# A change to a kernel

A Trainium2 kernel in raw Bass. Each change is traced through the code before it is run; then its result is given, and at the end why.

## The inputs

From the reference program:

~~~python
D_MODEL = 1024
BATCH = 1
SEQ = 512
DEPTH = 2
GRID_W = 64
CTX_LEN = 256
EPS = 1e-6
N_MOD = 6
F32 = jnp.float32
SSD_HEADS = 8
SSD_HEAD_DIM = 64
SSD_INNER = SSD_HEADS * SSD_HEAD_DIM
SSD_GROUPS = 2
SSD_STATE = 64
SSD_CONV_W = 3
SSD_CHUNK = 128
SSD_CONV_DIM = SSD_INNER + 2 * SSD_GROUPS * SSD_STATE
DIFF_HEADS = 4
DIFF_QK_DIM = 32
DIFF_V_DIM = 2 * DIFF_QK_DIM
DIFF_INNER = DIFF_HEADS * DIFF_V_DIM
MLA_HEADS = 4
MLA_Q_LORA = 192
MLA_KV_LORA = 128
MLA_NOPE = 64
MLA_ROPE = 32
MLA_V = 64
MLA_INNER = MLA_HEADS * MLA_V
MIX_WIDTH = SSD_INNER + DIFF_INNER + MLA_INNER
SSD_COLS = 2 * SSD_INNER + 2 * SSD_GROUPS * SSD_STATE + 2 * SSD_HEADS
DIFF_COLS = 3 * DIFF_HEADS * DIFF_V_DIM
MLA_COLS = MLA_Q_LORA + MLA_KV_LORA + MLA_ROPE
IN_COLS = SSD_COLS + DIFF_COLS + MLA_COLS
N_EXPERTS = 16
EC_CAPACITY = 2
EXPERT_FF = 1024
ROPE_BASE = 10000.0
Q_BLOCK = 128
kernel_name = 'hybrid_ssd_diffattn_mla_ecmoe_dit'
~~~

The reference program's inputs, by name, type and shape:

~~~text
x: float32 [1, 512, 1024]
c: float32 [1, 1024]
ctx: float32 [1, 256, 1024]
c_ctx: float32 [1024]
ada_w: float32 [2, 1024, 6144]
ada_b: float32 [2, 6144]
norm_mix_pre: float32 [2, 1024]
norm_mix_post: float32 [2, 1024]
norm_ffn_pre: float32 [2, 1024]
norm_ffn_post: float32 [2, 1024]
w_in: float32 [2, 1024, 2416]
ssd_conv_w: float32 [2, 3, 768]
ssd_conv_b: float32 [2, 768]
ssd_a_log: float32 [2, 2, 8]
ssd_dt_bias: float32 [2, 2, 8]
ssd_d: float32 [2, 8]
ssd_norm: float32 [2, 512]
diff_lam_q1: float32 [2, 32]
diff_lam_k1: float32 [2, 32]
diff_lam_q2: float32 [2, 32]
diff_lam_k2: float32 [2, 32]
diff_subln: float32 [2, 64]
mla_q_norm: float32 [2, 192]
mla_w_q_up: float32 [2, 192, 384]
mla_kv_norm: float32 [2, 128]
mla_w_kv_up: float32 [2, 128, 512]
w_out: float32 [2, 1024, 1024]
router_w: float32 [2, 1024, 16]
router_b: float32 [2, 16]
w_gate: float32 [2, 16, 1024, 1024]
w_up: float32 [2, 16, 1024, 1024]
w_down: float32 [2, 16, 1024, 1024]
~~~

## The kernel

This version passes the check below. Parts that the changes do not touch are left out, as marked.

~~~python
import itertools
import math
from contextlib import ExitStack
import numpy as np
import concourse.bass as bass
from concourse import mybir
ALU = mybir.AluOpType
ACT = mybir.ActivationFunctionType
F32 = mybir.dt.float32
U32 = mybir.dt.uint32
AX_X = mybir.AxisListType.X
P = 128
# ... lines 13 to 33 left out
NE, FF = 16, 1024
# ... lines 35 to 42 left out
XRING = [RING + EXTRA] * (DEPTH - 1) + [len(LAST_HOMES)]
SILU_AT = 6
K_ID, K_TRU, K_TRL, K_ROT, K_ONE = (i * P for i in range(5))
K_COS = 5 * P
K_SIN = K_COS + SEQ
K_EPS = K_SIN + SEQ
# ... lines 49 to 54 left out
K_END = K_SEL + NE
# ... lines 56 to 115 left out
def job_plan():
    at, n = {}, 0
    for l in range(DEPTH):
        q = len(query_tiles(l))
        first = [("hc", 2), ("kc", 1), ("vc", 1), ("lc", 1), ("hl", 4)] if l else [("par", 1), ("ada0", 4), ("h", NT)]
        for name, c in [*first,
# ... lines 122 to 125 left out
                        ("gm", streams(l)), ("rb", 2), ("tail", 3 * q + 3 * (q == NT)), ("lg", 1),
# ... lines 127 to 136 left out
def diff_jobs(n):
    order = [("score", 0, 0), ("score", 0, 1), ("block", 0, 0)] + [("latents", 0, 0)] * (n == DH * NT)
    order += [("score", 1, 0), ("score", 1, 1)]
    for u in range(n):
        order += [("score", u + 2, m) for m in range(2)] * (u + 2 < n) + [("turn", u, 0)]
# ... lines 142 to 151 left out
def pair_jobs(n):
    order = [("score", 0), ("block", 0), ("score", 1)]
    for u in range(2 * n):
        order += [("score", u + 2)] * (u + 2 < 2 * n) + [("turn", u)]
# ... lines 156 to 180 left out
def tail_job(base, n, kind, i):
    order, early = [("mix", 0)], n == NT
    for c in range(n):
        order += [("mix", c + 1)] * (c + 1 < n) + [("ctx", 0), ("ctx", 1)] * (early and c == 4) + [("out", c)]
        order += [("turn", c - 1)] * (c >= 1) + [("ctx", 2)] * (early and c == 4)
    order.append(("turn", n - 1))
# ... lines 187 to 200 left out
def completed(c, q):
    step = {t: [q.index(t)] for t in q}
    for _, n, t in chunks():
# ... lines 204 to 233 left out
class Slots:
# ... lines 235 to 242 left out
    def filled(self, j, turn=0):
        return self.s_full[j % NSLOT], turn + (j // NSLOT + 1)
    def freed(self, j, turn=0):
        return self.s_free[j % NSLOT], turn + (j // NSLOT + 1)
    def empty(self, j, turn=0):
        return (self.s_free[j % NSLOT], turn + j // NSLOT) if j >= NSLOT else self.first
# ... lines 249 to 257 left out
def build(nc, T, out):
    JOB = JOBS
    with ExitStack() as ctx:
# ... lines 261 to 266 left out
        K = sb("const", K_END)
# ... lines 268 to 295 left out
        J = Slots(ps, [sem(f"ps_full{i}") for i in range(NSLOT)], [sem(f"ps_free{i}") for i in range(NSLOT)],
                  (s_load, 16 * N_FIRST))
# ... lines 298 to 300 left out
        S = {n: sem(n) for n in [
            "aff_ctx", "gates_ctx", "rows_ctx", "choice_turned", "gate_used", "sums_full",
            "silu_ready", "mod_rows", "xn_ready", "h_by_dve", "h_by_act", "lam_dots", "lam_exps", "qk_roped", "late_keys0", "late_keys1", "mla_filled", "mla_copied",
            "negmax", "prob_ready", "o_ss", "o_rstd", "lat_ss", "lat_rstd", "lat_scaled", "kr_ready", "kr_all",
            "q_roped", "conv_mid", "xbc_ready", "dt_exp", "dt_w", "dt_ln", "neg_a", "la_ready",
            "dt_neg", "turned_cums", "spread_cums", "decayed",
# ... lines 307 to 319 left out
        def kc(c, n=P):
            return K[:, c:c + n]
        ident, ones, eps = kc(K_ID), kc(K_ONE), K[:, K_EPS:K_EPS + 1]
# ... lines 323 to 418 left out
        def last_sums(t):
            return expert_banks(DEPTH - 1)[(0, 3, 2, 1)[t - CT]][:, :]
        def expert_banks(l):
            return [J.tile(JOB[l, "lg"] + i) for i in range(NSLOT)]
# ... lines 423 to 436 left out
        def expert_block(l, n):
            b, turn = n % XRING[l], n // XRING[l] + 1
            if l == DEPTH - 1:
                b = LAST_HOMES[b]
            if b in range(RING):
                return [(0, 4, ring[b][:, :])], ring_full[b], 16 * (block_base(l) // RING + PRE_BLOCKS // RING + turn)
            if l < DEPTH - 1:
                pieces = extra_homes[b - RING]
                return pieces, extra_full[b - RING], 16 * len(pieces) * (l * expert_turns(0, b) + turn)
            return last_homes[b], last_full[b], 16 * len(last_homes[b]) * turn
# ... lines 447 to 491 left out
        def _(sp):
            def load(dst, src, signal):
                sp.dma_start(dst, src).then_inc(signal, 16)
            def block_used(l, b):
# ... lines 496 to 507 left out
                if b >= 18:
                    j = tail_job(JOB[l, "tail"], n, "out", n - 1)
# ... lines 510 to 515 left out
            for l in range(DEPTH):
# ... lines 517 to 527 left out
                for b in [*range(10), 11, 10, 12, 13, 15, 14, *range(16, PRE_BLOCKS)]:
                    src = srcs[b]
                    if l == 0 and b == 0:
                        load(K[:, :], T["const"][:, 0:K_END], s_load)
# ... lines 532 to 545 left out
                for n, (w, e, b) in enumerate(BLOCKS[l]):
# ... lines 547 to 565 left out
                    pieces, full, _ = expert_block(l, n)
# ... lines 567 to 574 left out
        def _(pool):
# ... lines 576 to 608 left out
            for l in range(DEPTH):
# ... lines 610 to 627 left out
                def spread_cums(i):
# ... lines 629 to 631 left out
                    pool.tensor_tensor(CS, CR[:, q[i] * P:(q[i] + 1) * P].unsqueeze(1).to_broadcast([P, HPG, P]),
                                       K[:, K_SEG:K_SEG + HPG].unsqueeze(2).to_broadcast([P, HPG, P]),
# ... lines 634 to 705 left out
        def _(act):
# ... lines 707 to 710 left out
            def phase():
                act.activation(dummy[0:1, 1:2], K[0:1, 0:1], ACT.Copy).then_inc(act_ph, 1)
# ... lines 713 to 794 left out
            for l in range(DEPTH):
# ... lines 796 to 821 left out
                def map_exps(u):
                    nk = n_keys(q[u % nq])
                    if u >= 2:
                        act.wait_ge(*J.filled(unit("turn", u - 2)))
# ... lines 826 to 840 left out
                for u in range(nu):
# ... lines 842 to 846 left out
                    copy_out(PT_d[u % 2][:, 0:nk], J.tile(unit("turn", u))[:, 0:nk], unit("turn", u))
# ... lines 848 to 895 left out
                def turned_probs(u):
# ... lines 897 to 899 left out
                    copy_out(PT_m[u % 4][:, 0:nk], J.tile(pair("turn", u))[:, 0:nk], pair("turn", u))
                def exponentials(u):
                    nk, j, c = n_keys(q[u // 2 % nq]), pair("score", u), u % 3
                    if u >= 3:
                        act.wait_ge(*J.filled(pair("turn", u - 3)))
# ... lines 905 to 944 left out
                act.activation(CR, J.tile(jb("acT"))[:, 0:TOK], ACT.Identity, bias=K[:, K_SEG + 4:K_SEG + 5],
                               scale=K[:, K_SEG + 5:K_SEG + 6]).then_inc(*J.free(jb("acT")))
                act.wait_ge(*J.filled(jb("acT") + 1))
                act.activation(CL, J.tile(jb("acT") + 1)[:, 0:TOK], ACT.Identity, bias=K[:, K_SEG + 5:K_SEG + 6],
                               scale=K[:, K_SEG + 6:K_SEG + 7]).then_inc(*J.free(jb("acT") + 1))
                act.wait_ge(*J.freed(jb("acT")))
                act.activation(dummy[0:1, 2:3], K[0:1, 0:1], ACT.Copy).then_inc(S["turned_cums"], 1)
# ... lines 952 to 1014 left out
                for s in range(2):
                    ins = act.activation(rdiag[0:NE, s * NE:(s + 1) * NE], K[0:NE, K_ID:K_ID + NE], ACT.Copy,
                                         scale=rbias[0:NE, s:s + 1])
                ins.then_inc(S["bias_spread"], 1)
                def tail(kind, i):
                    return tail_job(jb("tail"), nq, kind, i)
# ... lines 1021 to 1025 left out
                def logits_out(i):
                    act.wait_ge(S["routed"], stored(l) - nq + i + 1)
                    act.activation(lgT[:, q[i] * P:(q[i] + 1) * P], J.tile(tail("turn", i))[:, 0:P], ACT.Copy)\
                        .then_inc(*J.free(tail("turn", i)))
# ... lines 1030 to 1034 left out
                for i, t in enumerate(q):
# ... lines 1036 to 1039 left out
                    j = tail("out", i)
# ... lines 1041 to 1056 left out
                n0, px = l * NE, expert_banks(l)
                def hidden(e):
                    if ctx_on:
# ... lines 1060 to 1062 left out
                        act.activation(sg_c[64:P, :], px[1][0:64, 0:512], ACT.Silu).then_inc(S["silu_ctx"], 1)
# ... lines 1064 to 1066 left out
                    act.activation(hid_l, px[0][:, 0:512], ACT.Silu).then_inc(S["silu_lat"], 1)
                def weighted(e):
# ... lines 1069 to 1071 left out
                    act.activation(y_l[e % 2], px[1][:, 512:1024], ACT.Copy, scale=row_gate[:, e:e + 1]).then_inc(S["y_lat"], 1)
# ... lines 1073 to 1076 left out
                for e in range(NE):
# ... lines 1078 to 1085 left out
                    act.activation(hT_l[0], px[2][:, 512:1024], ACT.Copy).then_inc(S["hidT_lat"], 1)
                if not ctx_on:
                    act.wait_ge(*J.filled(jb("gf")))
                    for hf in range(2):
                        ins = act.activation(GBf[l][0][:, hf * 512:(hf + 1) * 512], px[1 + hf][:, 0:512], ACT.Copy)
# ... lines 1091 to 1149 left out
        def _(dve):
# ... lines 1151 to 1193 left out
            for l in range(DEPTH):
# ... lines 1195 to 1336 left out
                TT(mrope_t[R, :], lat, K[R, K_COS:K_COS + SEQ], ALU.mult).then_inc(dve_step, 1)
                dve.wait_ge(*v.next(dve_step))
                dve.wait_ge(*J.filled(j))
                TT(lat, J.tile(j)[R, 0:SEQ], K[R, K_SIN:K_SIN + SEQ], ALU.mult).then_inc(*J.free(j))
# ... lines 1341 to 1482 left out
                def diagonal(s):
                    TT(diag[s], ident.unsqueeze(1).to_broadcast([P, KD, P]),
# ... lines 1485 to 1547 left out
                def tail(kind, i):
                    return tail_job(jb("tail"), nq, kind, i)
# ... lines 1550 to 1555 left out
                def normed_out(i):
                    dve.wait_ge(*J.filled(tail("turn", i)))
                    if i >= 2:
                        dve.wait_ge(S["routed"], stored(l) - nq + i - 1)
                    dve.tensor_copy(fT[i % 2], J.tile(tail("turn", i))[:, :]).then_inc(S["ft_ready"], 1)
                def mixed_out(i):
                    j = tail("mix", i)
                    dve.wait_ge(*J.filled(j))
                    if i >= 2:
                        dve.wait_ge(*J.filled(tail("out", i - 2)))
                    TT(mixT[i % 2][:, 0:6, :], view(J.tile(j)[:, 0:6 * P], k=6),
                       fac[:, 0:6].unsqueeze(2).to_broadcast([P, 6, P]), ALU.mult).then_inc(*J.free(j))
                n0, px = l * NE, expert_banks(l)
# ... lines 1569 to 1577 left out
                def modulated_lat(x):
                    modulated_rows(x, xl[x % 2], px[3][:, 0:512], CAP_L, 2, 0, "lat_turned", "lat_mod")
                def modulated_ctx(x):
                    modulated_rows(x, xc[x % 2], px[3][:, 512:768], CAP_C, 4, 1, "rows_turned", "rows_mod")
# ... lines 1582 to 1609 left out
                def context_affinities():
                    j = tail("ctx", 0)
# ... lines 1612 to 1618 left out
                def context_choice():
                    j, lanes = tail("ctx", 1), slice(0, NE)
# ... lines 1621 to 1629 left out
                def context_rows():
                    j = tail("ctx", 2)
# ... lines 1632 to 1635 left out
                    dve.scalar_tensor_tensor(rows[:, 2 * NE:3 * NE], slots[:, 128:128 + NE], 4.0,
                                             K[:, K_ROW + 2:K_ROW + 3].to_broadcast([P, NE]), ALU.mult, ALU.add)\
# ... lines 1638 to 1642 left out
                for i, t in enumerate(q):
                    j = tail("out", i)
# ... lines 1645 to 1687 left out
                dve.scalar_tensor_tensor(two, slots[:, 0:128].rearrange("p (a n) -> p a n", n=64)[:, :, 0:NE], 2.0,
                                         K[:, K_ROW:K_ROW + 2].unsqueeze(2).to_broadcast([P, 2, NE]), ALU.mult, ALU.add)
# ... lines 1690 to 1699 left out
                def weighted(e):
# ... lines 1701 to 1703 left out
                    dve.tensor_scalar(y_c[e % 2], px[2][:, 0:256], row_gate[:, NE + e:NE + e + 1], None,
                                      ALU.mult).then_inc(S["y_ctx"], 1)
                def hidden_ctx(e):
                    dve.wait_ge(S["silu_ctx"], n0 + e + 1)
                    TT(hid_c[64:P, :], sg_c[64:P, :], px[1][64:P, 0:512], ALU.mult).then_inc(S["hid_ctx"], 1)
                def hidden_ctx_out(e):
                    dve.wait_ge(S["hid_ctx_turned"], n0 + e + 1)
                    dve.tensor_copy(hT_c[e % 2], px[3][:, 768:1024]).then_inc(S["hidT_ctx"], 1)
# ... lines 1712 to 1719 left out
                for e in range(NE):
                    if ctx_on and e == NE - 1:
                        for s in (1, 0):
                            TT(diagf[s], ident.unsqueeze(1).to_broadcast([P, KD, P]),
# ... lines 1724 to 1726 left out
                    if not ctx_on and e == NE - 1:
# ... lines 1728 to 1731 left out
                        TT(last_diag, ident.unsqueeze(1).to_broadcast([P, KD, P]),
                           cGf[:, :, 0].unsqueeze(2).to_broadcast([P, KD, P]), ALU.mult).then_inc(S["diag_ready"], 1)
                    dve.wait_ge(S["silu_lat"], n0 + e + 1)
                    TT(hid_l, hid_l, px[0][:, 512:1024], ALU.mult).then_inc(S["hid_lat"], 1)
# ... lines 1736 to 1794 left out
        def _(pe):
# ... lines 1796 to 1801 left out
            def arrived(j, turn=0):
                pe.wait_ge(ring_full[j % RING], turn + (j // RING + 1) * 16)
# ... lines 1804 to 1822 left out
            def turn_tile(j, src, n=KD):
                pe.wait_ge(*J.empty(j))
                o = J.tile(j)
                for k in range(n):
                    ins = pe.transpose(o[:, k * P:(k + 1) * P], src(k), ident)
# ... lines 1828 to 1864 left out
            def parameters_turned(l):
                j = JOB[l, "par"]
                pe.wait_ge(*J.empty(j))
                pe.transpose(J.tile(j)[:, 0:P], pack[:, l * P:(l + 1) * P], ident).then_inc(*J.fill(j))
# ... lines 1869 to 1883 left out
            def context_rows_of_layer(j):
                for t in range(CT):
                    next_rows_ready(t)
                    for k in range(KD):
# ... lines 1888 to 1891 left out
                        ins = pe.transpose(J.tile(j + b)[:, at:at + P], Fa[:, t, k * P:(k + 1) * P], ident)
                        if t == CT - 1 and k % 4 == 3:
                            ins.then_inc(*J.fill(j + b))
            def latent_rows_of_layer(j):
                for b in range(4):
                    pe.wait_ge(*J.empty(j + b))
                    for i in range(2):
                        k = 2 * b + i
                        for t in range(CT, NT):
# ... lines 1901 to 1903 left out
                            ins = pe.transpose(J.tile(j + b)[:, at:at + P], Fa[:, t, k * P:(k + 1) * P], ident)
# ... lines 1905 to 1921 left out
            for l in range(DEPTH):
# ... lines 1923 to 1971 left out
                def diff_values(u):
                    h, j, n = u // nq, unit("value", u), n_keys(q[u % nq]) // P
                    pe.wait_ge(*J.freed(unit("turn", u)))
# ... lines 1975 to 1996 left out
                for u in range(nu):
# ... lines 1998 to 2000 left out
                    turn_tile(unit("turn", u), lambda k: PD[u % 2][0][:, k * P:(k + 1) * P], n_keys(q[u % nq]) // P)
# ... lines 2002 to 2007 left out
                def turned_latent(i, n):
# ... lines 2009 to 2015 left out
                    ins = pe.transpose(J.tile(j)[0:m, 512 * b + P * s:512 * b + P * s + P], MT[i][:, b, c0:c0 + m], ident)
# ... lines 2017 to 2049 left out
                mm(J.tile(j)[R, 0:SEQ], K[R, K_ROT + MN:K_ROT + MQK], KT[R, 0, CTX:TOK], start=True, stop=True)\
# ... lines 2051 to 2089 left out
                def pair_values(i):
                    n, j = n_keys(q[i % nq]) // P, pair("value", i)
                    for u in (2 * i, 2 * i + 1):
                        pe.wait_ge(*J.freed(pair("turn", u)))
# ... lines 2094 to 2103 left out
                for u in range(2 * np_):
# ... lines 2105 to 2107 left out
                    turn_tile(pair("turn", u), lambda k: PM[u % 3][:, k * P:(k + 1) * P], n_keys(q[u // 2 % nq]) // P)
# ... lines 2109 to 2130 left out
                for at, j in ((8 - HPG, jb("acT")), (8, jb("acT") + 1)):
# ... lines 2132 to 2135 left out
                    for t in range(NT):
                        for g in range(4):
# ... lines 2138 to 2141 left out
                            if not last:
                                ins = mm(o[32 * g:32 * g + 32, t * P:(t + 1) * P], NLD[:, c - 8:c + 24], ident,
# ... lines 2144 to 2156 left out
                pe.transpose(J.tile(j)[:, 512:640], ident, ident).then_inc(*J.fill(j))
                pe.wait_ge(*w_.next(S["xbc_ready"], CONV_T))
                pe.wait_ge(*w_.next(S["cb_dots"]))
                for t in range(NT):
                    pe.wait_ge(*J.empty(jb("xT") + t))
                    if t in q:
                        mm(J.tile(jb("xT") + t)[:, 640:XC], BC[:, t * P:(t + 1) * P], K[:, K_GRP:K_GRP + SG],
# ... lines 2164 to 2252 left out
                pe.wait_ge(S["rec_out"], r0 + 2 * NT)
                pe.wait_ge(S["z_out"], z0 + nq - 1)
                for s in range(streams(l)):
                    gate_rows(jb("gm") + s, diag[s])
                phase(4)
                wr = view(wrt[:, l * KD * NE:(l + 1) * KD * NE], k=KD)
                j = jb("rb")
                pe.wait_ge(*J.empty(j))
                for k in range(KD):
                    mm(J.tile(j)[0:NE, 0:2], wr[:, k, :], mod3[:, 24 + k, :], start=k == 0, stop=False)
                mm(J.tile(j)[0:NE, 0:2], row_l[l][0:1, B_RB:B_RB + NE], ones[0:1, 0:2], start=False, stop=True)\
                    .then_inc(*J.fill(j))
                wo = [arrived(wb + 18), arrived(wb + 19)]
                def tail(kind, i):
                    return tail_job(jb("tail"), nq, kind, i)
                def mixed(i):
                    turn_tile(tail("mix", i),
                              lambda k: Y[:, q[i], k * P:(k + 1) * P] if k < 4 else matt[:, q[i], (k - 4) * P:(k - 3) * P], 6)
                def turned(i):
                    pe.wait_ge(S["x_ready"], 2 * (stored(l) - nq) + i + 1)
                    turn_tile(tail("turn", i), lambda k: Xt(q[i])[:, k * P:(k + 1) * P])
                def route(i):
                    if i == 0:
                        pe.wait_ge(*w_.next(S["wr_scaled"], 2 * streams(l)))
                    pe.wait_ge(S["ft_ready"], stored(l) - nq + i + 1)
                    s = 1 if q[i] < CT else 0
                    for k in range(KD):
                        r = 32 * (k % 4)
                        ins = mm(J.tile(tail("turn", i))[r:r + 32, 0:P], wrs[s][:, k * 32:(k + 1) * 32],
                                 fT[i % 2][:, k * P:(k + 1) * P], start=k < 4, stop=k >= 4)
                    ins.then_inc(S["routed"], 1)
                def out_half(i, hf):
                    o = J.tile(tail("out", i))
                    for k in range(KD):
                        mix = mixT[i % 2][:, k, :] if k < 6 else mlaT[:, k - 6, q[i] * P:(q[i] + 1) * P]
                        ins = mm(o[:, hf * 512:(hf + 1) * 512], mix, wo[hf][:, k, :], start=k == 0, stop=k == KD - 1)
                    return ins
                def logits(i, o, c):
                    t = q[i]
                    pe.wait_ge(*J.freed(tail("turn", i)))
                    return mm(o[:, c:c + NE], lgT[:, t * P:(t + 1) * P], K[:, K_SEL:K_SEL + NE],
                              start=True, stop=True)
                def context_logits():
                    j = tail("ctx", 0)
                    pe.wait_ge(*J.empty(j))
                    for i in range(CT):
                        ins = logits(i, J.tile(j), expert_column(q[i]))
                    ins.then_inc(*J.fill(j))
                def context_affinities_turned():
                    j = tail("ctx", 1)
                    pe.wait_ge(*w_.next(S["aff_ctx"]))
                    pe.wait_ge(*J.empty(j))
                    for t in range(CT):
                        c = expert_column(t)
                        ins = pe.transpose(J.tile(j)[0:NE, t * P:(t + 1) * P], ex[:, c:c + NE], ident)
                    ins.then_inc(*J.fill(j))
                def context_slots_turned():
                    j, lanes = tail("ctx", 2), slice(0, NE)
                    pe.wait_ge(*w_.next(S["gates_ctx"]))
                    pe.wait_ge(*J.empty(j))
                    for i, c in enumerate((2, 5)):
                        ins = pe.transpose(J.tile(j)[:, 64 * i:64 * i + NE], slotr[lanes, c * P:(c + 1) * P],
                                           K[lanes, K_ID:K_ID + NE])
                    ins.then_inc(*J.fill(j))
                j = jb("rb") + 1
                pe.wait_ge(*J.empty(j))
                pe.wait_ge(*w_.next(S["bias_spread"]))
                mm(J.tile(j)[:, 0:2 * NE], ones[0:NE, :], rdiag[0:NE, :], start=True, stop=True).then_inc(*J.fill(j))
                mixed(0)
                for i in range(nq):
                    if i + 1 < nq:
                        mixed(i + 1)
                    pe.wait_ge(*J.freed(tail("mix", i)))
                    j = tail("out", i)
                    pe.wait_ge(*J.empty(j))
                    out_half(i, 0)
                    if i:
                        turned(i - 1)
                    if ctx_on and i >= 3:
                        (context_logits, context_affinities_turned, context_slots_turned)[i - 3]()
# ... lines 2333 to 2347 stand in the diff
                        ins = pe.transpose(lg[0:2 * NE, 256 + half * P:256 + (half + 1) * P],
                                           ex[:, half * 48:half * 48 + 2 * NE], ident)
                    ins.then_inc(S["choice_turned"], 1)
                def slots_turned():
                    pe.wait_ge(*w_.next(S["topk_ready"]))
                    pe.wait_ge(*w_.next(S["gates_spread"]))
                    for c in (0, 1, 3, 4):
                        ins = pe.transpose(lg[:, 640 + c * 48:640 + c * 48 + 2 * NE], slotr[0:2 * NE, c * P:(c + 1) * P],
                                           K[0:2 * NE, K_ID:K_ID + 2 * NE])
                    ins.then_inc(S["choice_turned"], 1)
                def block(n):
                    pieces, full, value = expert_block(l, n)
                    pe.wait_ge(full, value)
                    return [buf[:, k * D:(k + 1) * D] for k0, k1, buf in pieces for k in range(k1 - k0)]
                def latent_rows_turned(x):
                    pe.wait_ge(got_lat[x % 2], 16 * ((n0 + x) // 2 + 1))
                    if x:
                        pe.wait_ge(S["lat_mod"], n0 + x)
                    for c in range(4):
                        ins = pe.transpose(px[3][:, c * P:(c + 1) * P], got_l[x % 2][:, c * P:(c + 1) * P], ident)
                    ins.then_inc(S["lat_turned"], 1)
                def context_rows_turned(x):
                    pe.wait_ge(got_ctx[x % 2], 16 * ((n0 + x) // 2 + 1))
                    if x:
                        pe.wait_ge(S["rows_mod"], n0 + x)
                        pe.wait_ge(S["hidT_ctx"], n0 + max(x - 1, 1))
                    for c in range(2):
                        ins = pe.transpose(px[3][:, 512 + c * P:512 + (c + 1) * P], got_c[x % 2][:, c * P:(c + 1) * P],
                                           ident)
                    ins.then_inc(S["rows_turned"], 1)
                def rows_turned(x):
                    latent_rows_turned(x)
                    if ctx_on:
                        context_rows_turned(x)
                def context_gate_up(e, b, gate, up, cs=range(4)):
                    for c in cs:
                        at = (c % 2) * P + (2 * b + c // 2) * CAP_C
                        for i, (w, hf) in enumerate(((gate, 0), (gate, 1), (up, 0), (up, 1))):
                            ins = mm(px[1][32 * i:32 * i + 32, 0:512], xc[e % 2][:, at:at + CAP_C],
                                     w[c][:, hf * 512:hf * 512 + 512], start=b + c == 0, stop=b * c == 3)
                    return ins
                def context_hidden_turned(e):
                    pe.wait_ge(S["hid_ctx"], n0 + e + 1)
                    pe.wait_ge(S["rows_mod"], n0 + (min(e + 2, NE) if e else 1))
                    for c in range(4):
                        ins = pe.transpose(px[3][:, 768 + c * 64:832 + c * 64], hid_c[64:P, c * P:(c + 1) * P],
                                           K[64:P, K_ID + 64:K_ID + P])
                    ins.then_inc(S["hid_ctx_turned"], 1)
                def context_down(e, b, w):
                    for c in range(4):
                        at = c * 64 + b * CAP_C
                        for i in range(4):
                            ins = mm(px[2][32 * i:32 * i + 32, 0:256], hT_c[e % 2][:, at:at + CAP_C],
                                     w[c][:, i * 256:(i + 1) * 256], start=b + c == 0, stop=b * c == 3)
                    return ins
                def gate_up(e, n):
                    pe.wait_ge(S["lat_mod"], n0 + e + 1)
                    if e:
                        pe.wait_ge(S["silu_lat"], n0 + e)
                        pe.wait_ge(S["hid_lat"], n0 + e)
                        if ctx_on:
                            pe.wait_ge(S["hid_ctx"], n0 + e)
                    both = ctx_on and e > 0
                    def lat(b, w, col):
                        for c in range(4):
                            at = c * P + b * CAP_L
                            for hf in range(2):
                                ins = mm(px[0][hf * 64:hf * 64 + 64, col:col + 512], xl[e % 2][:, at:at + CAP_L],
                                         w[c][:, hf * 512:hf * 512 + 512], start=b + c == 0, stop=b * c == 3)
                        return ins
                    gate, up = block(n), block(n + 1)
                    ins = lat(0, gate, 0)
                    if e == 0:
                        ins.then_inc(S["gate_used"], 1)
                    ins = lat(0, up, 512)
                    if e == 0:
                        latent_rows_turned(1)
                    if both and e > 1:
                        pe.wait_ge(S["rows_mod"], n0 + e + 1)
                        ins = context_gate_up(e, 0, gate, up)
                    ins.then_inc(S["blocks_used"], 1)
                    gate, up = block(n + 2), block(n + 3)
                    if both:
                        context_gate_up(e, 1, gate, up).then_inc(S["gu_ctx"], 1)
                    ins = lat(1, gate, 0)
                    if e == 0 and gates_alone(l) > 1:
                        ins.then_inc(S["gate_used"], 1)
                    lat(1, up, 512).then_inc(S["gu_lat"], 1)
                def hidden_turned(e, with_context=True):
                    if ctx_on and e and with_context:
                        context_hidden_turned(e)
                    pe.wait_ge(S["hid_lat"], n0 + e + 1)
                    for c in range(4):
                        ins = pe.transpose(px[2][:, 512 + c * P:512 + (c + 1) * P], hid_l[:, c * P:(c + 1) * P], ident)
                    ins.then_inc(S["hid_turned"], 1)
                def latent_down(b, w):
                    for c in range(4):
                        at = c * P + b * CAP_L
                        for hf in range(2):
                            ins = mm(px[1][hf * 64:hf * 64 + 64, 512:1024], hT_l[0][:, at:at + CAP_L],
                                     w[c][:, hf * 512:hf * 512 + 512], start=b + c == 0, stop=b * c == 3)
                    return ins
                def latent_down_ready(e):
                    pe.wait_ge(S["hidT_lat"], n0 + e + 1)
                    if e:
                        pe.wait_ge(S["y_lat"], n0 + e)
                def context_down_ready(e):
                    pe.wait_ge(S["hidT_ctx"], n0 + e + 1)
                    if e:
                        pe.wait_ge(S["y_ctx"], n0 + e)
                def down(e, n):
                    latent_down_ready(e)
                    if ctx_on:
                        context_down_ready(e)
                    w = block(n)
                    ins = latent_down(0, w)
                    if ctx_on and e:
                        ins = context_down(e, 0, w)
                    ins.then_inc(S["blocks_used"], 1)
                    w = block(n + 1)
                    if ctx_on and e:
                        context_down(e, 1, w).then_inc(S["down_ctx"], 1)
                    latent_down(1, w).then_inc(S["down_lat"], 1)
                def last_downs():
                    n = BLOCKS[l].index((2, NE - 2, 0))
                    context_hidden_turned(NE - 1)
                    context_down_ready(NE - 2)
                    w = [block(n), block(n + 1)]
                    context_down(NE - 2, 0, w[0])
                    context_down(NE - 2, 1, w[1]).then_inc(S["down_ctx"], 1)
                    latent_down_ready(NE - 2)
                    latent_down(0, w[0]).then_inc(S["blocks_used"], 1)
                    context_down_ready(NE - 1)
                    x = [block(n + 2), block(n + 3)]
                    context_down(NE - 1, 0, x[0])
                    context_down(NE - 1, 1, x[1]).then_inc(S["down_ctx"], 1)
                    latent_down(1, w[1]).then_inc(S["down_lat"], 1)
                    hidden_turned(NE - 1, with_context=False)
                    gate_rows(last_gate_job(l, 1), diagf[1])
                    parameters_turned(l + 1)
                    latent_down_ready(NE - 1)
                    latent_down(0, x[0]).then_inc(S["blocks_used"], 1)
# ... lines 2490 to 2495 stand in the diff
                    gate, up = block(0), block(1)
# ... lines 2497 to 2507 stand in the diff
                    pe.wait_ge(*J.freed(tail("turn", nq - 2)))
                    context_rows_turned(1)
                    for b in range(2):
                        ins = context_down(0, b, block(4 + b))
                    ins.then_inc(S["down_ctx"], 1)
                latent_rows_turned(0)
                def last_gate_rows():
                    pe.wait_ge(*w_.next(S["diag_ready"]))
                    for hf in range(2):
                        ins = mm(px[1 + hf][:, 0:512], ones, last_diag[:, 4 * hf:4 * hf + 4, :].rearrange("p k n -> p (k n)"),
                                 start=True, stop=True)
                    ins.then_inc(*J.fill(jb("gf")))
                def last_sums_up(i, t):
                    o, no = last_sums(t), last_hits[:, i * P:(i + 1) * P]
                    pe.wait_ge(sum_loaded[t], 16)
                    for hf in range(2):
                        mm(o[:, hf * 512:(hf + 1) * 512], ident, Fa[:, t, hf * 512:(hf + 1) * 512], start=True, stop=False)
                    pe.wait_ge(S["y_lat"], n0 + NE)
                    for hf in range(2):
# ... lines 2527 to 2532 stand in the diff
                        last_gate_rows()
                    if ctx_on and e == 0:
                        pe.wait_ge(S["rows_mod"], n0 + 2)
                        pe.wait_ge(S["hid_ctx"], n0 + 1)
                        n = BLOCKS[l].index((0, 1, 0))
                        context_gate_up(1, 0, block(n), block(n + 1))
                    if ctx_on and e == NE - 1:
                        last_downs()
                        continue
                    if e and not (ctx_on and e == 1) and (ctx_on or e < NE - 1):
                        down(e - 1, BLOCKS[l].index((2, e - 1, 0)))
                    hidden_turned(e)
                    if e == (0 if ctx_on else NE - 2):
                        down(e, BLOCKS[l].index((2, e, 0)))
                    if e + 2 < NE:
                        rows_turned(e + 2)
                if ctx_on:
                    pe.wait_ge(S["y_ctx"], n0 + NE)
                    for b in range(3):
                        block_rows(l + 1, 0, b)
                    phase(1)
                    pe.wait_ge(S["y_lat"], n0 + NE)
                    gate_rows(last_gate_job(l, 0), diagf[0])
                    block_rows(l + 1, 0, 3)
                    block_columns(l + 1, 0)
                else:
                    down(NE - 1, BLOCKS[l].index((2, NE - 1, 0)))
                    pe.wait_ge(S["hid_lat"], n0 + NE)
                    pe.wait_ge(S["lat_mod"], n0 + NE)
                    pe.wait_ge(*J.freed(jb("gf")))
                    for i, t in enumerate(q):
                        if i == nq - 1:
                            pe.wait_ge(S["y_lat"], n0 + NE)
                        last_sums_up(i, t)
_NAMES = ['x', 'c', 'ctx', 'c_ctx', 'ada_w', 'ada_b', 'norm_mix_pre', 'norm_mix_post', 'norm_ffn_pre',
          'norm_ffn_post', 'w_in', 'ssd_conv_w', 'ssd_conv_b', 'ssd_a_log', 'ssd_dt_bias', 'ssd_d', 'ssd_norm',
          'diff_lam_q1', 'diff_lam_k1', 'diff_lam_q2', 'diff_lam_k2', 'diff_subln', 'mla_q_norm', 'mla_w_q_up',
          'mla_kv_norm', 'mla_w_kv_up', 'w_out', 'router_w', 'router_b', 'w_gate', 'w_up', 'w_down']
def kernel(**inputs):
    import concourse.bacc as bacc
    from concourse.bass_utils import run_bass_kernel_spmd
    nc = bacc.Bacc("TRN2", target_bir_lowering=False, num_devices=1)
    arrays, T = {}, {}
    for name in _NAMES:
        arrays["in_" + name] = np.ascontiguousarray(inputs[name])
    arrays["in_const"] = constants()
    for name in _NAMES + ["const"]:
        T[name] = nc.dram_tensor("in_" + name, arrays["in_" + name].shape, F32, kind="ExternalInput").ap()
    out = nc.dram_tensor("out", (1, SEQ, D), F32, kind="ExternalOutput").ap()
    build(nc, T, out)
    r = run_bass_kernel_spmd(nc, [arrays], core_ids=[0])
    return r.results[0]["out"]
~~~

## The check

Each version is built for the chip and then run in the instruction-level simulator with its race detector on. The run must end, and the outputs must be finite and agree with the reference within bounds. A version can fail by a data race, a semaphore race, a deadlock, NaN or inf, wrong values, a read of memory that it has not written, or a refusal by the build. The simulator fills memory that was never written with NaN and refuses most reads of bytes that still belong to an earlier tile.

## Change 1, to the kernel above

~~~diff
--- before.py
+++ after.py
@@ -2333,15 +2333,21 @@
                     out_half(i, 1).then_inc(*J.fill(j))
                     if i:
                         route(i - 1)
+                n0, px = l * NE, expert_banks(l)
+                def busy_meanwhile(n):
+                    pe.wait_ge(*J.freed(tail("turn", nq - 2)))
+                    for _ in range(n):
+                        mm(px[2][:, 512:768], ident, K[:, 0:256], start=True, stop=True)
                 j = jb("lg")
                 lg = J.tile(j)
                 pe.wait_ge(*J.empty(j))
                 for i in latent_tiles(q)[:-1]:
                     logits(i, lg, logit_column(q, i)).then_inc(S["logits_up"], 1)
+                busy_meanwhile(4)
                 turned(nq - 1)
+                busy_meanwhile(2)
                 route(nq - 1)
                 logits(nq - 1, lg, logit_column(q, nq - 1)).then_inc(*J.fill(j))
-                n0, px = l * NE, expert_banks(l)
                 def affinities_turned():
                     pe.wait_ge(*w_.next(S["aff_ready"]))
                     for half in range(2):
@@ -2490,6 +2496,7 @@
                     latent_down(1, x[1]).then_inc(S["down_lat"], 1)
                 if ctx_on:
                     context_rows_turned(0)
+                busy_meanwhile(2 if ctx_on else 4)
                 affinities_turned()
                 if ctx_on:
                     pe.wait_ge(S["rows_mod"], n0 + 1)
@@ -2497,11 +2504,14 @@
                     context_gate_up(0, 0, gate, up)
                     gate, up = block(2), block(3)
                     context_gate_up(0, 1, gate, up, range(3))
+                    busy_meanwhile(6)
                     slots_turned()
                     context_gate_up(0, 1, gate, up, range(3, 4)).then_inc(S["gu_ctx"], 1)
                 else:
+                    busy_meanwhile(23)
                     slots_turned()
                 phase(1)
+                busy_meanwhile(6 if ctx_on else 16)
                 if ctx_on:
                     context_hidden_turned(0)
                     pe.wait_ge(S["hidT_ctx"], n0 + 1)
@@ -2527,6 +2537,7 @@
                         half = slice(hf * CAP_L, (hf + 1) * CAP_L)
                         ins = mm(o[:, hf * 512:(hf + 1) * 512], no[half, :], y_l[(NE - 1) % 2][half, :], start=False, stop=True)
                     ins.then_inc(S["sums_full"], 1)
+                busy_meanwhile(3)
                 for e in range(NE):
                     gate_up(e, BLOCKS[l].index((0, e, 0)))
                     if not ctx_on and e == NE - 1:
~~~

### Trace

1. Hunks in order.
 - Hunk 1 moves `n0, px = l * NE, expert_banks(l)` up and defines `busy_meanwhile(n)`. It waits on `J.freed(tail("turn", nq - 2))`, then issues n matmuls into `px[2][:, 512:768]` from `ident` and `K[:, 0:256]`, with no increment. Calls: 4 before `turned(nq - 1)`, 2 before `route(nq - 1)`.
 - Hunk 2: 2 or 4 before `affinities_turned()`.
 - Hunk 3: 6 (inside the open `context_gate_up(0, 1, ...)`) or 23 before `slots_turned()`; 6 or 16 after `phase(1)`.
 - Hunk 4: 3 before the expert loop.

2. Which slot is `px[2]`? It is `J.tile(JOB[l,"lg"] + 2)`. A tile holds 8 × 128 = 1024 fp32 columns, which is 4 KiB or two banks, and four tiles fill the 16 KiB partition, so the slots repeat every 4 jobs. `tail_job` for n = 6 ends: ctx0, ctx1, out4, turn3, ctx2, out5, turn4, turn5; then `lg`. Slot of lg+2 is slot of lg−2, which is turn4 = turn(nq−2). For n = 4 the end is out3, turn2, turn3, and lg−2 is turn2, again turn(nq−2). The awaited job is exactly the previous owner of the written slot.

3. Does `freed` cover every earlier access to that slot? `turned` writes all 1024 columns; `normed_out` on the vector queue copies `[:, :]` and raises `ft_ready`; `route` waits for that, writes `[r:r+32, 0:P]` and raises `routed`; `logits_out` waits for `routed`, reads, and increments `J.free(tail("turn", i))`. The chain ends at the awaited increment, so the wide vector read is behind it too.

4. Can the first wait hang? `route(nq-2)` is issued in the loop's last trip (`if i: route(i - 1)`), before the new code. `logits(i, ...)` for the latent tiles but the last already waits for the same `J.freed(tail("turn", i))`; `latent_tiles` itself is not printed, but `context_rows_turned(1)` was also preceded by this very wait. Nothing issued after the wait is needed for `logits_out(nq-2)` by the printed lines: it needs `routed` only up to that tile. No cycle appears.

5. Later calls repeat a wait on a count that only grows. `J.freed` returns a tuple and consumes no counter, unlike `w_.next`. The value j // 4 + 1 has one meeting increment, the `logits_out` one, so later calls pass at once.

6. Who else touches `px[2]` columns 512 to 1023 in the window up to the loop? The other printed tensor-queue targets are:
 - turn(nq−1), the row transposes and `context_hidden_turned(0)` in `px[3]`;
 - `lg` columns, up to 640 + 4·48 + 32 = 864, in `px[0]`;
 - `context_gate_up` in `px[1]`;
 - `context_down` in `px[2][:, 0:256]`.
 The vector read for `y_c` is `px[2][:, 0:256]`, the lower bank. Does the call of 3, issued while that read may run, collide? Columns 512 to 767 are the next 2 KiB bank, and the Trainium skill's PSUM page says accesses on different banks run clean.

7. `start=True` inside an open group: call of 6 falls between `range(3)` and `range(3, 4)` of the group in `px[1][..., 0:512]`. By the PSUM page the clear covers only the bank holding the output, here the upper bank of `px[2]`. No sum is open there; `context_down` accumulates in the lower bank.

8. Does leftover data reach a reader? The next user is `hidden_turned(0)`: transposes over all of `px[2][:, 512:1024]`, then `hid_turned`, and only after that the copy to `hT_l[0]`. Transposes overwrite, and the TensorE page states that matmuls complete in program order, so the two writes need no semaphore.

9. Operands: `ident` 128×128 and `K[:, 0:256]` are fp32 in SBUF; output 128×256 lies in one bank. `load(K[:, :], ...)` fills K, and `ident` has been used long before. No printed line rewrites K; the homes of late blocks are left out, though `ident` is read to the end.

10. Names: `px`, `n0` are bound before the first call in each layer; `nq`, `tail`, `mm` exist earlier. `phase` on this queue is left out; a call beside it adds no semaphore. The removed later binding had the same value, so the following closures are unchanged.

11. Weighing: no fault was found. The riskiest access is the first write into `px[2]` after turn(nq−2); it is closed by `pe.wait_ge(*J.freed(tail("turn", nq - 2)))`. The forecast is a pass, with dead results overwritten by `hidden_turned(0)`.

Verdict before the run: it passes the check (chance of passing: 93 in 100).

### Result

The version passed the check. It also gave the right result on a Trainium2 chip.

## Why change 1 passed

A near version failed with a data race:

~~~text
PsumBankConflict: PSUM bank conflict (core 0): DVE READ(ps1) and the earlier PE WRITE(ps1) both use PSUM bank 2, partitions 0-31, and nothing orders them: the earlier instruction is PE instruction #1674 and engine DVE is only synchronized with PE instructions through #1671.
Prior Instruction I-7933 :  PE Matmult out=[dt.float32@ps1_set+256:[[1024, 128], [1, 256]]] in=[dt.float32@const_set:[[1705, 128], [1, 256]], dt.float32@const_set:[[1705, 128], [1, 128]]] start_tensor_calc=True stop_tensor_calc=True tile_size=(128, 128) tile_position=(0, 0) 
[cut]
~~~

From that version to this one:

~~~diff
--- before.py
+++ after.py
@@ -2338,5 +2338,5 @@
                     pe.wait_ge(*J.freed(tail("turn", nq - 2)))
                     for _ in range(n):
-                        mm(px[2][:, 256:512], ident, K[:, 0:256], start=True, stop=True)
+                        mm(px[2][:, 512:768], ident, K[:, 0:256], start=True, stop=True)
                 j = jb("lg")
                 lg = J.tile(j)
~~~

The place most easily broken is a filler matmul that runs beside a vector-engine read of `px[2]`. Just before the loop, layer 0 issues `context_down(0, b, block(4 + b))` into `px[2][..., 0:256]` and raises `down_ctx`. `latent_rows_turned(0)` and `busy_meanwhile(3)` follow, and no printed line makes the filler wait for `y_c`.

What keeps it right is `mm(px[2][:, 512:768], ...)`. A tile is 1024 fp32 columns, two 2 KiB banks, so this output lies in the upper bank. The next printed use there is `hidden_turned(0)`'s transposes, on the same tensor queue. The earlier owner is closed by `pe.wait_ge(*J.freed(tail("turn", nq - 2)))`.

The near version wrote `px[2][:, 256:512]`. Its message shows `ps1_set+256` and a vector read, both in PSUM bank 2. The columns need not overlap: the PSUM skill page makes the unit bank × quadrant, and the message agrees.

The reader is likely `tensor_scalar(y_c[e % 2], px[2][:, 0:256], ...)`; the message does not name it. The vector engine is synchronized through #1671 and the conflict is #1674, three later. That fits the third matmul of `busy_meanwhile(3)` after the last `lat_turned` transpose, which is an inference.

The trace in hindsight. The forecast was right. 

Step 6 decided it: it set columns 512 to 767 against the `y_c` read of `px[2][:, 0:256]` and placed them in different banks. That is the one thing the near version changes. Step 11 ranked the first write after turn(nq−2) as riskiest, whereas the near version met its conflict in the other bank choice.

Recounted and holding: lg−2 is turn4 for six tiles and turn2 for four; the `lg` columns end at 640 + 192 + 32 = 864.

Steps 4, 9 and 10 leaned on left-out lines (`latent_tiles`, the late block homes, `phase`). The pass settles those doubts for the simulator, and the chip run gave the right result.

To carry over. When dummy matmuls are added into a spare part of a shared PSUM tile, check which 2 KiB bank their columns fall in and which engine may still be reading that bank, since disjoint columns of one bank still conflict.
